# A change to a kernel

A Trainium2 kernel in raw Bass. Each change is traced through the code before it is run; then its result is given, and at the end why.

## The inputs

From the reference program:

~~~python
D_MODEL = 1024
BATCH = 1
SEQ = 256
DEPTH = 1
D_MIX = D_MODEL
D_POOL = D_MIX // 2
D_ATTN = D_MIX - D_POOL
POOL_WINDOWS = (2, 4, 8, 16)
N_POOL_GROUPS = len(POOL_WINDOWS)
POOL_GROUP_DIM = D_POOL // N_POOL_GROUPS
HEAD_DIM = 64
N_HEADS = D_ATTN // HEAD_DIM
DILATION_PAIRS = ((128, 1), (512, 4), (2048, 16))
Q_BLOCK = 128
D_PROJ_IN = D_POOL + 3 * D_ATTN
D_FF = 2816
N_MOD = 9
EPS = 1e-6
DEPTH_2 = 2
N_MIXERS = 2
N_HEADS_2 = D_MODEL // HEAD_DIM
MIX_WIDTH = N_HEADS_2 * HEAD_DIM
N_KV_A = max(1, N_HEADS_2 // 8)
N_KV_B = max(1, N_HEADS_2 // 4)
WINDOW = 128
MOBA_BLOCK = 256
MOBA_TOPK = 3
MOBA_Q_CHUNK = 16
ROPE_THETA = 10000.0
NORM_EPS = 1e-5
NEG = -1e30
N_LAYERS_A = (DEPTH_2 + 1) // 2
N_LAYERS_B = DEPTH_2 // 2
IN_A = 2 * MIX_WIDTH + 2 * N_KV_A * HEAD_DIM
IN_B = 2 * MIX_WIDTH + 2 * N_KV_B * HEAD_DIM
_drawn_inputs = setup_inputs
def setup_inputs(seed=0):
    out = dict(first_inputs(seed))
    for name, value in second_inputs(seed + 1).items():
        if name != "x":
            out[name + "_2"] = value
    return out
def setup_inputs(seed=0):
    import zlib
    import numpy as np
    out = dict(_drawn_inputs(seed))
    spreads = {}
    factors = {'b_ada': 2.69,
     'g_ffn1': 7.367,
     'g_mix': 4.872,
     'pool_scale': 5.284,
     'g_ffn2': 7.279,
     'norm_g_2': 8.0,
     'sinks_a_2': 5.317,
     'final_g_2': 2.943}
    for name, (base, spread) in spreads.items():
        noise = np.random.default_rng([zlib.crc32(name.encode()), seed]).standard_normal(out[name].shape)
        drawn = base * np.exp(spread * noise) if base else spread * noise
        out[name] = jnp.asarray(drawn.astype(out[name].dtype))
    for name, factor in factors.items():
        out[name] = (out[name] * factor).astype(out[name].dtype)
    return out
~~~

## The kernel

This version passes the check below. Parts that the changes do not touch are left out, as marked.

~~~python
from contextlib import ExitStack
import numpy as np
import concourse.bass as bass
from concourse import mybir
F32 = mybir.dt.float32
F32R = mybir.dt.float32r
ALU = mybir.AluOpType
ACT = mybir.ActivationFunctionType
AX_X = mybir.AxisListType.X
P = 128
S = 256
D = 1024
DC = D // P
F = 2816
UC = 256
UNIT = DC * UC
FB = F // UC
NS = 3
HD = 64
NEG = -1e30
EPS1, EPS2 = 1e-6, 1e-5
# ... lines 22 to 26 left out
C_COS, C_SIN, C_COUNT, C_END = 1792, 2048, 2304, 2368
def shape_constants():
# ... lines 29 to 46 left out
    out[:, C_SIN:C_SIN + S] = np.sin(ang)
    for g in range(4):
        w = 2 ** (g + 1)
# ... lines 50 to 55 stand in the diff
    plans = {}
    for name in ("pool", "window", "causal"):
# ... lines 58 to 69 left out
        for what in order:
# ... lines 71 to 73 left out
            if kind in ("U", "K", "V", "KV", "Q", "Z", "W"):
                st.update(job=True, p=p, first=p == first_job)
                if kind == "Q":
# ... lines 77 to 82 stand in the diff
                    y += 1
# ... lines 84 to 107 left out
        for st, after in zip(steps, steps[1:]):
# ... lines 109 to 116 left out
ADA_SLOT = {a: 1 if 9 <= a < 20 else a % 2 for a in range(MOD_START, MOD_UNITS)}
# ... lines 118 to 128 left out
FFN_NORM = (0, 2)
RESIDUAL = {1: 0, 2: 1, 3: 2, 5: 3}
def build(nc, x, c, w_ada, b_ada, g_ffn1, w1_gate, w1_up, w1_down, g_mix, w_in, w_pool, pool_scale, w_out,
          g_ffn2, w2_gate, w2_up, w2_down, g_final, norm_g_2, w_in_a_2, sinks_a_2, w_in_b_2, w_out_2,
          final_g_2, shape_consts, out):
    with ExitStack() as ctx:
        def sb(name, shape, dt=F32):
            return ctx.enter_context(nc.sbuf_tensor(name, shape, dt))
        def sem(name):
            return ctx.enter_context(nc.semaphore(name))
# ... lines 139 to 143 left out
        hT = sb("hT", [P, DC, S])
        tmp = sb("tmp", [P, 4, S + 8])
        pw = sb("pw", [P, 2, S + 8])
        nhi = sb("nhi", [P, DC, S], F32R)
        nlo = sb("nlo", [P, DC, S], F32R)
        sq = sb("sq", [P, 4, S])
        tn = sb("tn", [P, 4, S])
        std = sb("std", [P, S])
        rstd = sb("rstd", [P, S])
# ... lines 153 to 155 left out
        kraw = sb("kraw", [P, 2, S])
# ... lines 157 to 159 left out
        vv = sb("vv", [P, 2, 512])
# ... lines 161 to 164 left out
        og = sb("og", [P, 2, S])
        yhi = sb("yhi", [P, DC, S], F32R)
        ylo = sb("ylo", [P, DC, S], F32R)
        consts = sb("consts", [P, C_END])
        ones = sb("ones", [P, P])
        wpool = sb("wpool", [P, 4, P])
        biasT = sb("biasT", [P, 72])
        gainT = sb("gainT", [P, 60])
        cpad = sb("cpad", [P, DC, 32])
        mod = sb("mod", [P, 72])
        coefA = sb("coefA", [P, 3, DC])
        gate_h = sb("gate_h", [P, 2, DC])
        sinks = sb("sinks", [P, 16])
# ... lines 178 to 183 stand in the diff
        esink = sb("esink", [P, 4, 2])
# ... lines 185 to 187 left out
        acc = [ctx.enter_context(nc.psum_tensor(f"acc{i}", [P, 512], F32)) for i in range(4)]
        sc = [ctx.enter_context(nc.psum_tensor(f"sc{i}", [P, 512], F32)) for i in range(2)]
        tp0 = ctx.enter_context(nc.psum_tensor("tp0", [P, 512], F32))
        stat = ctx.enter_context(nc.psum_tensor("stat", [P, 512], F32))
# ... lines 192 to 195 left out
        ss_ps = stat[:, 0:S]
        mod1_ps, mod2_ps, mod3_ps = stat[:, S:S + 4], sc[0][:, 0:4], acc[3][:, 0:4]
        row_ps = acc[0:2]
# ... lines 199 to 211 stand in the diff
        hid_lo = [hlo, ylo[:, 0:2]]
# ... lines 213 to 215 left out
        landed = [sem(f"landed{s}") for s in range(NS)]
# ... lines 217 to 228 left out
        set_done = sem("set_done")
        rows_t = sem("rows_t")
        gains_done = sem("gains_done")
# ... lines 232 to 236 left out
        mod_done = sem("mod_done")
        res_done = sem("res_done")
        sq_done = sem("sq_done")
# ... lines 240 to 245 stand in the diff
        silu_done = sem("silu_done")
# ... lines 247 to 250 left out
        job_done = sem("job_done")
# ... lines 252 to 288 left out
        in_w = {"pool": by_chunk(w_in[0]), "window": by_chunk(w_in_a_2[0]), "causal": by_chunk(w_in_b_2[0])}
        out_w = {"pool": by_chunk(w_out[0]), "window": by_chunk(w_out_2[0]), "causal": by_chunk(w_out_2[1])}
        first_col = {"pool": dict(U=0, Q=512, K=1024, V=1536), "window": dict(Q=0, KV=1024, Z=1280),
# ... lines 292 to 300 stand in the diff
            return local % 2, kv, HD * v
        @block.sync
        def _(sp):
            def load_unit(u, view, add=0, reps=None):
                if u >= NS or reps is not None:
                    sp.wait_ge(lo_done, u - NS + 1 + (3 * reps if reps is not None else 0))
                sp.dma_start(raw[:, u % NS, :].rearrange("p (c n) -> p c n", c=view.shape[1]),
                             view).then_inc(landed[u % NS], 16)
# ... lines 309 to 390 left out
        def _(pool):
            steps = [0]
            def link(ins):
                steps[0] += 1
                ins.then_inc(pool_step, 1)
                pool.wait_ge(pool_step, steps[0])
# ... lines 397 to 400 left out
            def add_squares(k):
                for m in range(1, 4):
                    pool.wait_ge(sq_done, DC * k + m + 1)
                    if m > 1:
                        pool.wait_ge(sqs_done, 3 * (k - 1) + m - 1)
                    first = sq[:, 0] if m == 1 else std[:, :]
                    nc.gpsimd.tensor_tensor(std[:, :], first, sq[:, m], ALU.add).then_inc(sqs_done, 1)
# ... lines 408 to 443 left out
            for st in PLANS["pool"]:
# ... lines 445 to 448 left out
                elif st["kind"] == "SC":
                    for h in range(max(2, 4 * st["i"]), 4 * st["i"] + 4):
                        bias(h)
# ... lines 452 to 459 stand in the diff
                if u >= UNITS:
                    return
                n = 16 * (u // NS + 1)
                act.wait_ge(landed[u % NS], n + 16 * reps if reps is not None else n)
                nc.scalar.activation(whi[:, u % NS], raw[:, u % NS], ACT.Copy).then_inc(hi_done, 1)
            def squares(k, chunks=range(DC)):
                for m in chunks:
                    act.wait_ge(res_done, DC * k + m + 1)
                    if m >= 4:
                        if k == 0:
                            act.wait_ge(ss_done, m - 3)
                        else:
                            act.wait_ge(sqs_done, 3 * (k - 1) + max(m - 4, 1))
                    nc.scalar.activation(sq[:, m % 4], hT[:, m], ACT.Square).then_inc(sq_done, 1)
            def load_exp():
                nc.scalar.activation(junk[:, 6:7], tiny[:, 0:1], ACT.Exp)
            def load_sqrt(n):
# ... lines 477 to 505 stand in the diff
                elif kind == "Z":
# ... lines 507 to 516 left out
                if kind == "Z" or (kind == "Q" and st["next"]["kind"] == "TPV") or (kind == "V" and st["next"]["kind"] == "SC"):
                    return
# ... lines 519 to 526 stand in the diff
                    for src in range(2):
                        if st["mixer"] == "window":
                            to, of = kd[64 * half:64 * half + 64, src], kraw[64 * src:64 * src + 64, 0]
                        else:
# ... lines 531 to 536 stand in the diff
                    s = h % 4
                    act.wait_ge(nm_done, h + 1)
                    if st["mixer"] == "window":
                        head = st["local"] + n
                        nc.scalar.activation(esink[:, s], nm[:, s], ACT.Exp, bias=sinks[:, head:head + 1])
                    for b, (lo, up) in enumerate(((0, P), (P, SW))):
                        ins = nc.scalar.activation(prob[:, s, lo:up], prob[:, s, lo:up], ACT.Exp,
                                                   bias=nm[:, s, b:b + 1], accum_out=den[:, s, b:b + 1])
# ... lines 545 to 559 left out
            def mixer(name):
                before = None
                for st in PLANS[name]:
# ... lines 563 to 591 left out
                    elif st["kind"] in ("OUTB", "OUT"):
# ... lines 593 to 595 left out
                        else:
                            k = MIX_NORM[name] + 1
# ... lines 598 to 604 stand in the diff
            def ffn(f):
                base, n0 = FFN_UNIT[f], FB * f
                done = (FB * 3 - 1) * f
                def silu(i, reps=None):
                    add = reps if reps is not None else 0
                    if n0 + i > 0:
                        act.wait_ge(hid_done, n0 + i + add)
# ... lines 612 to 638 left out
                high(u + 3 * n + 4)
# ... lines 640 to 646 stand in the diff
            act.dma_start(rowsB[24:32, :], g_final.rearrange("(k p) -> k p", p=P)).then_inc(rows_in, 16)
            act.wait_ge(gains_done, 2)
            act.wait_ge(set_done, 4)
            nc.scalar.activation(cpad[:, :, 0], gainT[:, 52:60], ACT.Silu).then_inc(c_done, 1)
# ... lines 651 to 657 stand in the diff
            high(1)
            high(2)
# ... lines 660 to 663 left out
            high(FFN_UNIT[0] + 3 * FB + 2)
            mixer("pool")
            deviation(2)
# ... lines 667 to 683 stand in the diff
            for j in range(4):
# ... lines 685 to 691 left out
            nc.scalar.activation(fst[:, 1], fst[:, 0], ACT.Sqrt, bias=tiny[:, 1:2], scale=1.0 / D).then_inc(fstd_done, 1)
        @block.vector
        def _(dve):
            steps = [0]
            def link(ins):
                steps[0] += 1
                ins.then_inc(dve_step, 1)
                dve.wait_ge(dve_step, steps[0])
            def low(u, reps=None):
                if u >= UNITS:
                    return
                dve.wait_ge(hi_done, u + 1 + (3 * reps if reps is not None else 0))
                nc.vector.tensor_tensor(wlo[:, u % NS], raw[:, u % NS], whi[:, u % NS].bitcast(F32),
                                        ALU.subtract).then_inc(lo_done, 1)
            def residual(k, chunks=range(DC)):
                for m in chunks:
                    dve.wait_ge(delta, DC * RESIDUAL[k] + 2 * (m // 2) + 2)
                    bank = acc[m // 2] if k in (1, 3) else out_acc[RESIDUAL[k]][m // 2]
                    upd = bank[:, (m % 2) * S:(m % 2 + 1) * S]
                    if k == 5:
                        ins = nc.vector.tensor_tensor(hT[:, m], upd, hT[:, m], ALU.add)
                    else:
                        gate = mod[:, 40 + m:41 + m] if k == 2 else gate_h[:, k // 2, m:m + 1]
                        ins = nc.vector.scalar_tensor_tensor(out=hT[:, m], in0=upd, scalar=gate, in1=hT[:, m],
                                                             op0=ALU.mult, op1=ALU.add)
                    ins.then_inc(res_done, 1)
            def inverse_deviation(k):
# ... lines 719 to 743 stand in the diff
                slot = macc_slot(a)
                last = max([n for n in range(a) if (n % 2 if n < MOD_START else macc_slot(n)) == slot], default=-1)
                if last >= 0:
                    dve.wait_ge(mod_cols, last + 1 + add)
                nc.vector.tensor_reduce(macc[:, slot], ada[:, slot].rearrange("p c n -> p n c"), AX_X,
                                        ALU.add).then_inc(macc_done, 1)
            def mod_out(a, count=2, reps=None):
# ... lines 751 to 757 stand in the diff
            def coefficient(k, lo=0, up=8):
# ... lines 759 to 761 left out
            def copy_row(n):
# ... lines 763 to 765 left out
                nc.vector.tensor_copy(macc[:, n % 2], row_ps[n % 2][:, 0:UC]).then_inc(macc_done, 1)
# ... lines 767 to 800 left out
            def rope(st):
                one = st["mixer"] == "window" and st["kind"] == "ROTK"
                dve.wait_ge(job_out, st["p"] + 1)
                if st["r"]:
# ... lines 805 to 811 stand in the diff
                    a, b, co, si = rope_c, rope_s, cos2, sin2
                    to = kraw[:, :, :] if st["kind"] == "ROTK" else qT[:, :, :]
                nc.vector.tensor_tensor(a, src, co, ALU.mult).then_inc(dve_step, 1)
# ... lines 815 to 817 left out
                nc.vector.tensor_tensor(to, a, b, ALU.add).then_inc(rope_done, 1)
            def masked_max(st, n):
                h = st["h"] + n
                s = h % 4
                dve.wait_ge(sc_done, h + 1)
                if st["mixer"] == "pool":
                    dve.wait_ge(alibi_done, h + 1)
                    mask = alibi[:, h % 2]
                else:
                    at = C_WIN if st["mixer"] == "window" else C_CAUSAL
                    mask = consts[:, at:at + SW]
                for b, (lo, up) in enumerate(((0, P), (P, SW))):
                    ins = nc.vector.tensor_tensor_reduce(out=prob[:, s, lo:up], in0=sc[h % 2][:, lo:up],
                                                         in1=mask[:, lo:up], scale=1.0, scalar=NEG,
                                                         op0=ALU.add, op1=ALU.max, accum_out=mx[:, s, b:b + 1])
                ins.then_inc(sm_read, 1)
                dve.wait_ge(sm_read, h + 1)
                if st["mixer"] == "window":
                    head = st["local"] + n
                    nc.vector.tensor_scalar(nm[:, s], mx[:, s], sinks[:, head:head + 1], -1.0, ALU.max,
                                            ALU.mult).then_inc(nm_done, 1)
                else:
                    nc.vector.tensor_scalar(nm[:, s], mx[:, s], -1.0, None, ALU.mult).then_inc(nm_done, 1)
# ... lines 841 to 851 left out
            def outputs(st):
                for n in range(2):
# ... lines 854 to 865 left out
                    nc.vector.tensor_tensor(ylo[:, ch], og[:, g % 2], yhi[:, ch].bitcast(F32),
                                            ALU.subtract).then_inc(ylo_done, 1)
            def mixer(name):
                before, query = None, None
                for st in PLANS[name]:
# ... lines 871 to 876 stand in the diff
                        rope(st)
                        if kind == "ROTQ":
                            low(query["u"] + NS)
                    elif kind == "SC":
                        masked_max(st, 0)
# ... lines 882 to 891 stand in the diff
                            divide(st, 1)
                        masked_max(st, 3)
# ... lines 894 to 904 stand in the diff
                        copy_late_row(st["i"])
# ... lines 906 to 911 stand in the diff
                nc.vector.scalar_tensor_tensor(out=sz[:, :, :], in0=sz[:, :, :], scalar=1.0, in1=pair, op0=ALU.add,
                                               op1=ALU.mult).then_inc(z_done, 1)
            def ffn(f):
# ... lines 915 to 917 left out
                def hidden_product(i, reps=None):
                    add = reps if reps is not None else 0
# ... lines 920 to 957 left out
                low(u + 3)
                dve.wait_ge(ffn_used, 3 * n + done + 4)
# ... lines 960 to 967 stand in the diff
                    mod_out(34)
                    dve.wait_ge(mod_done, MOD_UNITS)
                    link(nc.vector.tensor_scalar(gate_h[:, 1], mod[:, 64:72], 0.5, None, ALU.mult))
# ... lines 971 to 977 stand in the diff
                    mod_out(19, 1)
                    dve.wait_ge(mod_done, 20)
                    link(coefficient(1))
# ... lines 981 to 987 stand in the diff
            dve.wait_ge(c_done, 1)
# ... lines 989 to 994 stand in the diff
# ... lines 995 to 1009 left out
            dve.wait_ge(mod_done, 32)
            link(coefficient(2))
# ... lines 1012 to 1023 stand in the diff
            nc.vector.tensor_reduce(fst[:, 0], fss[:, :, :], AX_X, ALU.add).then_inc(fsum_done, 1)
# ... lines 1025 to 1033 left out
        def _(pe):
            mm = nc.tensor.matmul
# ... lines 1036 to 1039 left out
            def sum_squares(k, m, first, last=False):
                if m is None:
                    pe.wait_ge(sqs_done, 3 * k)
                else:
                    pe.wait_ge(sq_done, DC * k + m + 1)
                src = std[:, :] if m is None else sq[:, m % 4]
                mm(ss_ps, ones[:, :], src, start=first, stop=last).then_inc(ss_done, 1)
            def sums_within(k, n):
                if n == 6:
                    sum_squares(k, None, True)
                elif n == 7:
                    sum_squares(k, 4, False)
                    sum_squares(k, 5, False)
            def sums_after(k):
                sum_squares(k, 6, False)
                sum_squares(k, 7, False, True)
            def mod_sum(a, to, reps=None):
                pe.wait_ge(macc_done, a + 1 + (reps if reps is not None else 0))
                slot = macc_slot(a)
                for n in range(2):
                    ins = mm(to[:, n:n + 1], macc[:, slot, n * P:(n + 1) * P], ones[:, 0:1],
                             start=True, stop=True)
                ins.then_inc(mod_cols, 1)
# ... lines 1063 to 1086 left out
            def project(bank, slot, k=None, chunks=(0, 1), over=range(DC)):
                hi, lo = rows8(whi, slot), rows8(wlo, slot)
                order = [(m, ch) for m in chunks for ch in range(DC)]
                if k is not None:
                    order = [(m, ch) for ch in over for m in chunks]
                for m, ch in order:
                    if k is not None and m == 0:
                        pe.wait_ge(nlo_done, DC * tnum[k] + ch + 1)
                    at = slice(m * P, (m + 1) * P)
                    ins = split_product(bank[:, m * S:(m + 1) * S], hi[:, ch, at], lo[:, ch, at],
                                        nhi[:, ch], nlo[:, ch], ch == 0 and (k is None or m == 0), ch == DC - 1)
                return ins
            def project_rows(bank, slot, col, width, at0):
                hi, lo = rows8(whi, slot), rows8(wlo, slot)
                for b in range(2):
                    for ch in range(DC):
                        tok = slice(b * P, (b + 1) * P)
                        to = bank[:, at0 + b * width:at0 + (b + 1) * width]
# ... lines 1105 to 1110 left out
            def job(st):
                kind, p = st["kind"], st["p"]
                if p >= 2:
                    pe.wait_ge(job_out, p - 1)
# ... lines 1115 to 1120 stand in the diff
                    for n in range(2):
                        g = 2 * st["i"] + n
                        ins = mm(bank[:, n * S:(n + 1) * S], wpool[:, g], tmp[:, g, 8:8 + S], start=True, stop=True)
                    ins.then_inc(job_done, 1)
# ... lines 1125 to 1130 left out
                if kind == "V":
                    ins = project_rows(bank, u % NS, 0, UC, 0)
# ... lines 1133 to 1138 stand in the diff
                        pe.wait_ge(macc_done, 29)
                        pe.wait_ge(mod_done, 28)
                    transposes(st["next"], 0)
# ... lines 1142 to 1153 stand in the diff
                    pe.wait_ge(rope_done, st["r"])
                if st["h_before"]:
                    pe.wait_ge(sm_read, st["h_before"])
                if st["kind"] == "ROTK" and st["mixer"] == "window":
                    mm(rot_ps[:, 0:S], rotation, kraw[:, 0], start=True, stop=True).then_inc(rot_done, 1)
# ... lines 1159 to 1186 left out
            def values(st, pair):
                h, g = st["h"] + 2 * pair, st["g"] + pair
# ... lines 1189 to 1194 stand in the diff
                    mm(to[64 * n:64 * n + 64, 0:S], vv[:, 0, cols[n]:cols[n] + HD], probT[:, n, 0:S], start=True,
# ... lines 1196 to 1241 left out
            def out_step(st, before):
# ... lines 1243 to 1276 left out
                if kind == "OUTB":
                    out_product(st, 0, 0, late, False, True).then_inc(delta, 1)
                    out_product(st, 0, 1, late, False, True).then_inc(delta, 1)
                else:
                    if j >= 2:
# ... lines 1282 to 1288 stand in the diff
                    kind = st["kind"]
                    if st.get("job"):
# ... lines 1291 to 1305 left out
                    elif kind == "MOD":
                        ps = mod3_ps
                        if st["i"] == 30:
                            pe.wait_ge(sm_read, st["h"])
                            ps = mod2_ps
# ... lines 1311 to 1314 left out
            def ffn(f):
# ... lines 1316 to 1356 left out
                for start, end in ((1, FB - 1),) if f == 0 else ((1, 3), (3, FB - 1)):
                    with pe.Fori(start, end) as j:
# ... lines 1359 to 1363 left out
                        if f == 0:
                            pe.wait_ge(mod_done, 9 + j)
                            mod_sum(9, mod1_ps[:, 0:2], reps=j)
# ... lines 1367 to 1385 stand in the diff
                    late_rows(22)
            pe.wait_ge(consts_in, 16)
            pe.wait_ge(rows_in, 128)
            nc.tensor.transpose(sc[0][:, 0:72], rowsA, ident[0:72, 0:72]).then_inc(rows_t, 1)
            nc.tensor.transpose(sc[0][:, 128:188], rowsB, ident[0:60, 0:60]).then_inc(rows_t, 1)
# ... lines 1391 to 1409 left out
            pe.wait_ge(tables_in, 16)
# ... lines 1411 to 1420 stand in the diff
def y_chunk(st, n):
    return st["local"] // 2 + n + (4 if st["mixer"] == "pool" else 0)
# ... lines 1423 to 1425 left out
        for st in PLANS[name]:
# ... lines 1427 to 1449 left out
~~~

## The check

Each version is built for the chip and then run in the instruction-level simulator with its race detector on. The run must end, and the outputs must be finite and agree with the reference within bounds. A version can fail by a data race, a semaphore race, a deadlock, NaN or inf, wrong values, a read of memory that it has not written, or a refusal by the build. The simulator fills memory that was never written with NaN and refuses most reads of bytes that still belong to an earlier tile.

## Change 1, to the kernel above

~~~diff
--- before.py
+++ after.py
@@ -50,6 +50,7 @@
         out[:, C_COUNT + 16 * g:C_COUNT + 16 * (g + 1)] = w / np.minimum(np.arange(16) + 1, w)
     return out
 MIX_NORM = {"pool": 1, "window": 4, "causal": 5}
+STAT = {4: 3, 5: 4}
 def mixer_plan():
     u, p, r, h, g, y, z = 3 * FB, 0, 0, 0, 0, 0, 0
     mods = MOD_START
@@ -77,6 +78,8 @@
                     q = p
                 p += 1
                 st["zs"] = z if kind == "Z" and i else 0
+                st["z"] = z
+                st["rcol"] = name != "pool" and kind == "Q" and i == 0
                 z += kind == "Z"
                 if kind == "W":
                     st["y"] = y
@@ -178,6 +181,8 @@
         fgain = sb("fgain", [P, D])
         tiny = sb("tiny", [P, 4])
         junk = sb("junk", [P, 8])
+        norm_cols = sb("norm_cols", [P, 3, DC])
+        rcol = sb("rcol", [P, 2])
         mx = sb("mx", [P, 4, 2])
         nm = sb("nm", [P, 4, 2])
         den = sb("den", [P, 4, 2])
@@ -199,13 +204,16 @@
         late_row_ps = tp0
         pair_ps = [tp0, acc[2], acc[3], sc[1]]
         rope_c, rope_s = tn[:, 0:2], tn[:, 2:4]
+        cos_r, sin_r, rstd3 = sq[:, 0], sq[:, 1], sq[:, 2]
+        rcol_ps = stat[:, S + 8:S + 10]
+        plain_sq = [tmp[:, m, 0:S] for m in range(4)] + [pw[:, m, 0:S] for m in range(2)] + [og[:, m] for m in range(2)]
         rowsA = kd[0:72, 0, 0:P]
         rowsB = kd[0:60, 1, 0:P]
         ident = consts[:, C_IDENT:C_IDENT + P]
         rotation = consts[:, C_ROT:C_ROT + P]
-        cos2 = consts[:, C_COS:C_COS + S].unsqueeze(1).to_broadcast([P, 2, S])
-        sin2 = consts[:, C_SIN:C_SIN + S].unsqueeze(1).to_broadcast([P, 2, S])
-        cos1, sin1 = consts[:, C_COS:C_COS + S], consts[:, C_SIN:C_SIN + S]
+        cos2 = cos_r.unsqueeze(1).to_broadcast([P, 2, S])
+        sin2 = sin_r.unsqueeze(1).to_broadcast([P, 2, S])
+        rstd2 = rstd[:, :].unsqueeze(1).to_broadcast([P, 2, S])
         silu_g = tmp[:, 0:2, 0:S]
         hidden = tmp[:, 2:4, 0:S]
         hid_hi = [hhi, yhi[:, 0:2]]
@@ -240,6 +248,16 @@
         sqs_done = sem("sqs_done")
         ss_done = sem("ss_done")
         std_done = sem("std_done")
+        cols_done = sem("cols_done")
+        root_done = sem("root_done")
+        rstd_done = sem("rstd_done")
+        rcol_sum = sem("rcol_sum")
+        rcol_done = sem("rcol_done")
+        zr_done = sem("zr_done")
+        plain_done = sem("plain_done")
+        plain_sums = sem("plain_sums")
+        plain_mm = sem("plain_mm")
+        plain_std = sem("plain_std")
         t_done = sem("t_done")
         nhi_done = sem("nhi_done")
         nlo_done = sem("nlo_done")
@@ -292,9 +310,11 @@
                      "causal": dict(Q=0, K=1024, V=1280, Z=1536)}
         gain_col = {0: 0, 1: 8, 2: 16, 3: 24, 4: 32, 5: 40}
         def norm_gain(k, m):
-            return coefA[:, k, m:m + 1] if k < 3 else gainT[:, gain_col[k] + m:gain_col[k] + m + 1]
+            return coefA[:, k, m:m + 1]
         def norm_shift(k, m):
-            return mod[:, 24 * k + m:24 * k + m + 1] if k < 3 else tiny[:, 2:3]
+            return mod[:, 24 * k + m:24 * k + m + 1]
+        def input_gain(k, m):
+            return norm_cols[:, 0, m:m + 1] if k == 4 else gainT[:, gain_col[5] + m:gain_col[5] + m + 1]
         def head_place(mixer, local):
             kv = {"pool": local // 2, "window": local // 8, "causal": local // 4}[mixer]
             v = {"pool": local, "window": local // 8, "causal": local // 4}[mixer]
@@ -452,8 +472,14 @@
             add_squares(2)
             for a in range(32, MOD_UNITS):
                 product(a)
-            for k in range(3, 6):
-                add_squares(k)
+            add_squares(3)
+            pool.wait_ge(plain_done, DC)
+            for m in range(1, DC):
+                ins = nc.gpsimd.tensor_tensor(plain_sq[0], plain_sq[0], plain_sq[m], ALU.add)
+                if m < DC - 1:
+                    link(ins)
+            ins.then_inc(plain_sums, 1)
+            add_squares(4)
         @block.scalar
         def _(act):
             def high(u, reps=None, by=None):
@@ -477,29 +503,52 @@
                 nc.scalar.activation(junk[:, n:n + 1], tiny[:, 0:1], ACT.Sqrt)
             def deviation(k):
                 act.wait_ge(ss_done, DC + 5 * k)
-                eps = tiny[:, 0:1] if k <= 3 else tiny[:, 1:2]
+                eps = tiny[:, 0:1] if k < 3 else tiny[:, 3:4] if k == 3 else tiny[:, 1:2]
                 nc.scalar.activation(std[:, :], ss_ps, ACT.Sqrt, bias=eps, scale=1.0 / D).then_inc(std_done, 1)
+            def input_high(k, chunks=range(DC)):
+                for m in chunks:
+                    act.wait_ge(res_done, DC * (3 if k == 4 else 5) + m + 1)
+                    nc.scalar.activation(nhi[:, m], hT[:, m], ACT.Copy, scale=input_gain(k, m)).then_inc(nhi_done, 1)
+                    if m >= 4:
+                        act.wait_ge(sqs_done, 3 * (STAT[k] - 1) + max(m - 4, 1))
+                    if k == 4:
+                        nc.scalar.activation(sq[:, m % 4], hT[:, m], ACT.Square,
+                                             scale=norm_cols[:, 2, m:m + 1]).then_inc(sq_done, 1)
+                    else:
+                        nc.scalar.activation(sq[:, m % 4], hT[:, m], ACT.Square).then_inc(sq_done, 1)
             def norm_high(k, chunks=range(DC)):
                 for m in chunks:
                     act.wait_ge(t_done, DC * tnum[k] + m + 1)
                     nc.scalar.activation(nhi[:, m], tn[:, m % 4], ACT.Identity,
                                          bias=norm_shift(k, m)).then_inc(nhi_done, 1)
             def job(st):
-                act.wait_ge(job_done, st["p"] + 1)
+                kind, i, mixer = st["kind"], st["i"], st["mixer"]
+                if kind == "Z":
+                    act.wait_ge(zr_done, st["z"] + 1)
+                else:
+                    act.wait_ge(job_done, st["p"] + 1)
                 bank = acc[st["p"] % 2]
                 pair = bank[:, :].rearrange("p (b n) -> p b n", b=2)
-                kind, i, mixer = st["kind"], st["i"], st["mixer"]
                 if kind == "U":
                     ins = nc.scalar.activation(tmp[:, 2 * i:2 * i + 2, 8:8 + S], pair, ACT.Copy)
                 elif kind == "K":
                     to = kd[:, 2 * i:2 * i + 2] if mixer == "pool" else kraw[:, :, :]
                     ins = nc.scalar.activation(to, pair, ACT.Copy)
+                elif kind == "V" and mixer == "pool":
+                    ins = nc.scalar.activation(vv[:, :, UC * i:UC * (i + 1)], pair, ACT.Copy)
                 elif kind == "V":
-                    ins = nc.scalar.activation(vv[:, :, UC * i:UC * (i + 1)], pair, ACT.Copy)
+                    act.wait_ge(rcol_done, 2)
+                    for b in range(2):
+                        ins = nc.scalar.activation(vv[:, b, UC * i:UC * (i + 1)], pair[:, b], ACT.Copy,
+                                                   scale=rcol[:, b:b + 1])
                 elif kind == "KV":
                     nc.scalar.activation(kraw[:, 0], bank[:, 0:S], ACT.Copy)
-                    ins = nc.scalar.activation(vv[:, :, 0:P], bank[:, S:2 * S].rearrange("p (b n) -> p b n", b=2),
-                                               ACT.Copy)
+                    high(st["u"] + NS)
+                    deviation(STAT[4])
+                    act.wait_ge(rcol_done, 1)
+                    for b in range(2):
+                        ins = nc.scalar.activation(vv[:, b, 0:P], bank[:, S + b * P:S + (b + 1) * P], ACT.Copy,
+                                                   scale=rcol[:, b:b + 1])
                 elif kind == "Q":
                     ins = nc.scalar.activation(qT[:, :, :] if mixer == "pool" else qraw[:, :, :], pair, ACT.Copy,
                                                scale=SCALE)
@@ -519,8 +568,11 @@
                 if kind == "W":
                     act.wait_ge(job_out, st["p"] + 1)
                     nc.scalar.activation(yhi[:, 2 * i:2 * i + 2], kraw[:, :, :], ACT.Copy).then_inc(yhi_done, 1)
-                else:
+                elif kind != "KV":
                     high(st["u"] + NS)
+                if kind == "K" and mixer == "causal":
+                    deviation(STAT[5])
+                    load_exp()
             def duplicate(st):
                 act.wait_ge(rope_done, st["r"] + 1)
                 for half in range(2):
@@ -531,6 +583,10 @@
                             to, of = kd[64 * half:64 * half + 64, src::2], kraw[64 * src:64 * src + 64, :]
                         ins = nc.scalar.activation(to, of, ACT.Copy)
                 ins.then_inc(kd_done, 1)
+                if st["mixer"] == "window":
+                    act.wait_ge(plain_mm, 1)
+                    nc.scalar.activation(std[:, :], ss_ps, ACT.Sqrt, bias=tiny[:, 0:1], scale=1.0 / D).then_inc(plain_std, 1)
+                    load_exp()
             def softmax(st, heads=range(4)):
                 for n in heads:
                     h = st["h"] + n
@@ -598,7 +654,10 @@
                             act.wait_ge(delta, DC * RESIDUAL[k] + 2 * j + 2)
                             if j == 0:
                                 load_sqrt(k)
-                            squares(k, range(2 * j, 2 * j + 2))
+                            if name == "pool":
+                                squares(k, range(2 * j, 2 * j + 2))
+                            else:
+                                input_high(5, range(2 * j, 2 * j + 2))
                         if j < 3 or name == "causal":
                             high(st["u"] + NS)
                     before = st
@@ -640,7 +699,12 @@
                 act.wait_ge(ffn_used, 3 * n + done + 5)
                 high(u + 3 * n + 5)
                 load_sqrt(FFN_NORM[f] + 1)
-                squares(FFN_NORM[f] + 1)
+                if f == 0:
+                    squares(1)
+                else:
+                    input_high(4)
+                    for m in range(DC):
+                        nc.scalar.activation(plain_sq[m], hT[:, m], ACT.Square).then_inc(plain_done, 1)
             for at, g in ((8, g_mix), (16, g_ffn2), (32, norm_g_2), (48, pool_scale)):
                 rows = g.rearrange("a (k p) -> (a k) p", p=P)
                 act.dma_start(rowsB[at:at + rows.shape[0], :], rows).then_inc(rows_in, 16)
@@ -651,7 +715,10 @@
             load_sqrt(0)
             squares(0)
             deviation(0)
+            act.wait_ge(cols_done, 1)
+            nc.scalar.activation(norm_cols[:, 2], norm_cols[:, 1], ACT.Sqrt, bias=tiny[:, 1:2]).then_inc(root_done, 1)
             nc.scalar.activation(junk[:, 6:7], tiny[:, 0:1], ACT.Silu)
+            act.wait_ge(root_done, 1)
             norm_high(0, range(0, 6))
             high(0)
             norm_high(0, range(6, 8))
@@ -667,17 +734,9 @@
             norm_high(2)
             high(FFN_UNIT[1] + 2)
             ffn(1)
-            deviation(3)
             high(FFN_UNIT[1] + 3 * FB + 2)
-            squares(4)
-            deviation(4)
-            norm_high(4)
-            load_exp()
             act.wait_ge(late_in, 32)
             mixer("window")
-            deviation(5)
-            norm_high(5)
-            load_exp()
             high(PLANS["causal"][0]["u"] + 2)
             mixer("causal")
             load_sqrt(7)
@@ -719,25 +778,40 @@
                 dve.wait_ge(std_done, k + 1)
                 link(nc.vector.reciprocal(rstd[:, :], std[:, :]))
             def normalise(k):
-                if k > 0:
-                    inverse_deviation(k)
+                inverse_deviation(k)
                 for m in range(DC + 1):
                     if m < DC:
-                        if k == 3:
-                            nc.vector.scalar_tensor_tensor(out=hT[:, m], in0=hT[:, m], scalar=norm_gain(k, m),
-                                                           in1=rstd[:, :], op0=ALU.mult,
-                                                           op1=ALU.mult).then_inc(res_done, 1)
-                            continue
                         if m >= 4:
                             dve.wait_ge(nlo_done, DC * tnum[k] + m - 3)
                         nc.vector.scalar_tensor_tensor(out=tn[:, m % 4], in0=hT[:, m], scalar=norm_gain(k, m),
                                                        in1=rstd[:, :], op0=ALU.mult, op1=ALU.mult).then_inc(t_done, 1)
-                    if m > 0 and k != 3:
+                    if m > 0:
                         n = m - 1
                         dve.wait_ge(nhi_done, DC * tnum[k] + n + 1)
                         nc.vector.scalar_tensor_tensor(out=nlo[:, n], in0=tn[:, n % 4], scalar=norm_shift(k, n),
                                                        in1=nhi[:, n].bitcast(F32), op0=ALU.add,
                                                        op1=ALU.subtract).then_inc(nlo_done, 1)
+            def input_low(k, m):
+                dve.wait_ge(nhi_done, DC * tnum[k] + m + 1)
+                nc.vector.scalar_tensor_tensor(out=nlo[:, m], in0=hT[:, m], scalar=input_gain(k, m),
+                                               in1=nhi[:, m].bitcast(F32), op0=ALU.mult,
+                                               op1=ALU.subtract).then_inc(nlo_done, 1)
+            def token_scales(k):
+                dve.wait_ge(std_done, STAT[k] + 1)
+                nc.vector.reciprocal(rstd[:, :], std[:, :]).then_inc(rstd_done, 1)
+                dve.wait_ge(rstd_done, k - 3)
+                link(nc.vector.tensor_tensor(cos_r, consts[:, C_COS:C_COS + S], rstd[:, :], ALU.mult))
+                link(nc.vector.tensor_tensor(sin_r, consts[:, C_SIN:C_SIN + S], rstd[:, :], ALU.mult))
+            def token_column(k):
+                dve.wait_ge(rcol_sum, k - 3)
+                nc.vector.tensor_copy(rcol[:, :], rcol_ps).then_inc(rcol_done, 1)
+            def plain_inverse():
+                dve.wait_ge(plain_std, 1)
+                link(nc.vector.reciprocal(rstd3, std[:, :]))
+            def first_output(chunks):
+                for m in chunks:
+                    nc.vector.scalar_tensor_tensor(out=hT[:, m], in0=hT[:, m], scalar=gainT[:, gain_col[3] + m:gain_col[3] + m + 1],
+                                                   in1=rstd3, op0=ALU.mult, op1=ALU.mult).then_inc(res_done, 1)
             def reduce_products(a, reps=None):
                 add = reps if reps is not None else 0
                 dve.wait_ge(prod_done, products(a) + add)
@@ -751,7 +825,7 @@
                 n = 2 * count
                 dve.wait_ge(mod_cols, a + count + (reps if reps is not None else 0))
                 late = reps is None and 19 <= a
-                ps = (mod3_ps if late and 22 <= a < 30 else mod2_ps if late and a != 32 else mod1_ps)[:, 0:n]
+                ps = (mod3_ps if late and 22 <= a < 30 else mod2_ps if late and a < 32 else mod1_ps)[:, 0:n]
                 at = 2 * a if reps is None else reps * 2 + 2 * a
                 nc.vector.tensor_tensor(mod[:, bass.ds(at, n)], ps, biasT[:, bass.ds(at, n)],
                                         ALU.add).then_inc(mod_done, count)
@@ -805,7 +879,7 @@
                     dve.wait_ge(rope_done, st["r"])
                 if one:
                     src, ps = kraw[:, 0], rot_ps[:, 0:S]
-                    a, b, to, co, si = rope_c[:, 0], rope_s[:, 0], kraw[:, 0], cos1, sin1
+                    a, b, to, co, si = rope_c[:, 0], rope_s[:, 0], kraw[:, 0], cos_r, sin_r
                 else:
                     src = kraw[:, :, :] if st["kind"] == "ROTK" else qraw[:, :, :]
                     ps = rot_ps[:, :].rearrange("p (b n) -> p b n", b=2)
@@ -871,6 +945,10 @@
                     kind = st["kind"]
                     if kind == "Q":
                         query = st
+                        if st["rcol"]:
+                            token_column(MIX_NORM[name])
+                    if st.get("first") and name != "pool":
+                        token_scales(MIX_NORM[name])
                     if st.get("job"):
                         job(st)
                     elif kind in ("ROTK", "ROTQ"):
@@ -882,10 +960,12 @@
                         masked_max(st, 1)
                         if before["kind"] in ("Z", "V"):
                             divide(st, 0)
+                            if before["kind"] == "Z":
+                                scale_z(before)
                             divide(st, 1)
+                            masked_max(st, 2)
                             if before["kind"] == "Z":
                                 gate(before)
-                            masked_max(st, 2)
                         else:
                             divide(st, 0)
                             masked_max(st, 2)
@@ -894,11 +974,19 @@
                         divide(st, 2)
                         divide(st, 3)
                         low((before if before["kind"] in ("Z", "V") else query)["u"] + NS)
+                        if name == "window":
+                            if before["i"] == 0:
+                                plain_inverse()
+                            elif before["i"] < 3:
+                                first_output(range(4 * before["i"] - 4, 4 * before["i"]))
                     elif kind == "TPV":
                         outputs(st)
                     elif kind in ("OUTB", "OUT"):
                         if name != "causal":
                             residual(MIX_NORM[name] + 1, range(2 * st["i"], 2 * st["i"] + 2))
+                        if name == "window":
+                            input_low(5, 2 * st["i"])
+                            input_low(5, 2 * st["i"] + 1)
                         if st["i"] < 3 or name == "causal":
                             low(st["u"] + NS)
                     elif kind == "ROW":
@@ -906,6 +994,10 @@
                     elif kind == "MOD":
                         mod_out(st["i"])
                     before = st
+            def scale_z(st):
+                dve.wait_ge(job_done, st["p"] + 1)
+                pair = acc[st["p"] % 2][:, :].rearrange("p (b n) -> p b n", b=2)
+                nc.vector.tensor_tensor(pair, pair, rstd2, ALU.mult).then_inc(zr_done, 1)
             def gate(st):
                 dve.wait_ge(job_out, st["p"] + 1)
                 pair = acc[st["p"] % 2][:, :].rearrange("p (b n) -> p b n", b=2)
@@ -960,8 +1052,8 @@
                 hidden_product(n + 1)
                 hidden_low(n + 1, buf=1)
                 low(u + 4)
-                low(u + 5)
                 if f == 0:
+                    low(u + 5)
                     mod_out(9 + n, 1)
                     reduce_products(10 + n)
                 if f == 1:
@@ -971,7 +1063,15 @@
                 else:
                     dve.wait_ge(mod_done, 19)
                     link(nc.vector.tensor_scalar(gate_h[:, 0], mod[:, 16:24], 0.5, None, ALU.mult))
-                residual(FFN_NORM[f] + 1)
+                if f == 0:
+                    residual(1)
+                else:
+                    for m in range(DC):
+                        residual(3, (m,))
+                        if m:
+                            input_low(4, m - 1)
+                    input_low(4, DC - 1)
+                    low(u + 5)
                 if f == 0:
                     copy_late_row(20)
                     copy_late_row(21)
@@ -981,7 +1081,8 @@
                     mod_out(20)
             nc.vector.memset(tiny[:, 0:1], EPS1)
             nc.vector.memset(tiny[:, 1:2], EPS2)
-            nc.vector.memset(tiny[:, 2:3], 0.0).then_inc(set_done, 1)
+            nc.vector.memset(tiny[:, 2:3], 0.0)
+            nc.vector.memset(tiny[:, 3:4], EPS1 * EPS2).then_inc(set_done, 1)
             dve.wait_ge(rows_t, 2)
             nc.vector.tensor_copy(biasT[:, :], sc[0][:, 0:72]).then_inc(gains_done, 1)
             nc.vector.tensor_copy(gainT[:, :], sc[0][:, 128:188]).then_inc(gains_done, 1)
@@ -989,6 +1090,9 @@
             for m in range(DC):
                 dve.wait_ge(x_t, 2 * (m // 2) + 2)
                 nc.vector.tensor_copy(hT[:, m], acc[m // 2][:, (m % 2) * S:(m % 2 + 1) * S]).then_inc(res_done, 1)
+            dve.wait_ge(gains_done, 2)
+            nc.vector.tensor_tensor(norm_cols[:, 0], gainT[:, 24:32], gainT[:, 32:40], ALU.mult)
+            nc.vector.tensor_tensor(norm_cols[:, 1], gainT[:, 24:32], gainT[:, 24:32], ALU.mult).then_inc(cols_done, 1)
             copy_row(0)
             inverse_deviation(0)
             for i in range(4):
@@ -1012,12 +1116,10 @@
             normalise(2)
             low(FFN_UNIT[1] + 2)
             ffn(1)
-            normalise(3)
             low(FFN_UNIT[1] + 3 * FB + 2)
-            normalise(4)
             dve.wait_ge(late_in, 32)
+            dve.wait_ge(cols_done, 1)
             mixer("window")
-            normalise(5)
             low(PLANS["causal"][0]["u"] + 2)
             mixer("causal")
             dve.wait_ge(fss_done, 4)
@@ -1115,6 +1217,12 @@
                 if st["zs"]:
                     pe.wait_ge(z_done, st["zs"])
                 bank = acc[p % 2]
+                if st["mixer"] == "window" and (st["first"] or st["rcol"]):
+                    pe.wait_ge(res_done, DC * 3 + 2 * (p % 2) + 2)
+                elif st["mixer"] == "causal" and st["first"]:
+                    pe.wait_ge(res_done, DC * 5 + 6)
+                elif st["mixer"] == "causal" and kind == "V":
+                    pe.wait_ge(res_done, DC * 5 + 8)
                 if kind == "W":
                     pe.wait_ge(pooled, 2 * st["i"] + 2)
                     pe.wait_ge(wpool_in, 16)
@@ -1133,6 +1241,10 @@
                 elif kind == "KV":
                     project(bank, u % NS, k, chunks=(0,))
                     ins = project_rows(bank, u % NS, P, P, S)
+                elif st.get("rcol"):
+                    project(bank, u % NS, chunks=(0,))
+                    token_columns(MIX_NORM[st["mixer"]])
+                    ins = project(bank, u % NS, chunks=(1,))
                 elif kind == "Q" and st["next"]["kind"] == "TPV":
                     project(bank, u % NS, chunks=(0,))
                     if st["mixer"] == "pool":
@@ -1142,12 +1254,24 @@
                     transposes(st["next"], 1)
                     ins = project(bank, u % NS, chunks=(1,))
                 elif kind == "Z":
+                    if st["mixer"] == "window" and st["i"] == 0:
+                        pe.wait_ge(plain_sums, 1)
+                        pe.wait_ge(rcol_done, 1)
+                        mm(ss_ps, ones[:, :], plain_sq[0], start=True, stop=True).then_inc(plain_mm, 1)
                     project(bank, u % NS, chunks=(0,))
                     scores(st["next"], (0, 1))
                     ins = project(bank, u % NS, chunks=(1,))
                 else:
                     ins = project(bank, u % NS, k)
                 ins.then_inc(job_done, 1)
+                if st["first"] and st["mixer"] != "pool":
+                    for n, m in enumerate((None, 4, 5, 6, 7)):
+                        sum_squares(STAT[k], m, n == 0, n == 4)
+            def token_columns(k):
+                pe.wait_ge(rstd_done, k - 3)
+                for b in range(2):
+                    ins = mm(rcol_ps[:, b:b + 1], rstd[:, b * P:(b + 1) * P], ident[:, 0:1], start=True, stop=True)
+                ins.then_inc(rcol_sum, 1)
             def rotate(st):
                 pe.wait_ge(job_out, st["p"] + 1)
                 if st["r"]:
@@ -1189,6 +1313,8 @@
                 pe.wait_ge(pt_done, h + 2)
                 if g >= 2:
                     pe.wait_ge(og_done, g - 1)
+                if st["mixer"] == "window" and st["local"] == 0:
+                    pe.wait_ge(plain_std, 1)
                 to = o_ps[pair]
                 cols = [head_place(st["mixer"], st["local"] + 2 * pair + n)[2] for n in range(2)]
                 for n in range(2):
@@ -1282,7 +1408,8 @@
                         pe.wait_ge(res_done, DC * k + 2 * (j - 1))
                     for m in range(2):
                         out_product(st, j, m, range(DC), True, True).then_inc(delta, 1)
-                        sums_within(k, 2 * j + m)
+                        if k == 2:
+                            sums_within(k, 2 * j + m)
             def mixer(name):
                 before = None
                 for st in PLANS[name]:
@@ -1367,19 +1494,21 @@
                     if end == 3:
                         mod_sum(32, mod1_ps[:, 0:2])
                         mod_sum(33, mod1_ps[:, 2:4])
+                if f == 1:
+                    pe.wait_ge(mod_done, 34)
+                    mod_sum(34, mod1_ps[:, 0:2])
+                    mod_sum(35, mod1_ps[:, 2:4])
                 for m, ins in down(base + 32, FB - 1, buf=1):
                     ins.then_inc(delta, 1)
                     if f == 0 and m == 5:
                         mod_sum(19, mod2_ps[:, 0:2])
-                    if f == 1 and m == 1:
-                        mod_sum(34, mod2_ps[:, 0:2])
-                        mod_sum(35, mod2_ps[:, 2:4])
-                    sums_within(k + 1, m)
+                    if f == 0:
+                        sums_within(1, m)
                 if f == 0:
                     late_rows(20)
                     late_rows(21)
-                sums_after(k + 1)
                 if f == 0:
+                    sums_after(1)
                     pe.wait_ge(mod_done, 20)
                     mod_sum(20, mod2_ps[:, 0:2])
                     mod_sum(21, mod2_ps[:, 2:4])
@@ -1411,10 +1540,7 @@
             mixer("pool")
             sums_after(2)
             ffn(1)
-            for n, m in enumerate((4, 5, 6, 7, None)):
-                sum_squares(4, m, n == 0, n == 4)
             mixer("window")
-            sums_after(5)
             mixer("causal")
 tnum = {0: 0, 1: 1, 2: 2, 4: 3, 5: 4}
 z_pairs = {"window": 4, "causal": 12}
~~~

### Trace

1. The hunks, in diff order.
   - Plan: `STAT`, `st["z"]`, `st["rcol"]`.
   - SBUF: `norm_cols` (96 B) and `rcol` (8 B) are new. `cos_r`, `sin_r`, `rstd3` alias `sq[0..2]`. `plain_sq` aliases `tmp`, `pw`, `og`. `rcol_ps` is stat columns S+8, S+9.
   - Ten new semaphores.
   - Pool: `add_squares(3)`, a plain sum, `add_squares(4)`.
   - ACT: `input_high`, a deviation inside KV and K, `rcol` scales on V, `zr_done` before Z, a second square root in `duplicate`.
   - DVE: `input_low`, `token_scales`, `token_column`, `plain_inverse`, `first_output`, `scale_z`. `mod_out(34)` now reads `mod1_ps`.
   - PE: sums after a mixer's first job, `token_columns`, a plain sum in window Z0, new `res_done` waits. Modulation sums 34 and 35 move ahead of the last down product.

2. Algebra. The first output is y = h·g3/sqrt(mean h² + EPS1). Normalising y again gives h·g3·g4/sqrt(mean(g3²h²) + EPS2·mean h² + EPS1·EPS2). `norm_cols[:, 1]` is g3², and the root with bias `tiny[:, 1:2]` gives sqrt(g3² + EPS2). Squaring h with that scale gives (g3² + EPS2)h², and `tiny[:, 3:4]` holds EPS1·EPS2. The forms agree. Q and K take the token factor through `cos_r` and `sin_r`, V through `rcol`, Z through `rstd2`, so each projection is scaled once.

3. Semaphore counts.
   - `res_done`: x 8, residual(1) 16, residual(2) 24, residual(3) 32, `first_output` 40, residual(5) 48. `input_high(4)` waits 25..32 and `input_high(5)` waits 41..48.
   - `ss_done`: 8, 13, 18, 23, 28, against DC + 5k with k = 3 and 4. The plain product increments `plain_mm` instead.
   - `sqs_done`: three per set. For STAT 3, m = 4, 5, 6, 7 wait 7, 7, 8, 9. PE's None source waits 9, then 12.
   - `std_done`: 4 and 5, as `token_scales` asks. `nlo_done` follows `tnum` 3 and 4.
   - `set_done` still gets one increment from the group of `tiny` memsets.

4. Does `cos_r` overwrite squares PE still reads? `token_scales` waits `std_done`. ACT raised it after `ss_done` 23, the last of the five sums, so PE's reads are over. In the window OUT steps `input_high(5)` writes `sq[0]` only after `res_done` 41, which DVE raises after its last rope and after `first_output`. The aliases are ordered.

5. `std` and `ss_ps` are used twice in window. PE's plain product waits `rcol_done` 1. That follows `rcol_sum`, then `rstd_done`, then DVE's reciprocal reading `std`, and before that ACT's read of `ss_ps`. So neither PE's write of stat nor ACT's second write of `std` meets an open read. `values` for local 0 waits `plain_std`, which covers an `o_ps` lying in stat. The Trainium skill's PSUM page asks for guarding by bank × quadrant rather than by address; DVE's read of `rcol_ps` shares the stat bank and is covered by that same `rcol_done` wait.

6. `plain_sq`. ACT writes it after `input_high(4)`, so after `res_done` 32 and the last down product. `silu_g` and `hidden` have been consumed by then. Pool waits `plain_done` 8 and links each in-place add except the last, which carries `plain_sums`. `og` is rewritten only in `outputs`, which depends on `values` and so on `plain_std`. `first_output` rewrites `hT` after `plain_std`, so ACT's squares have read it.

7. `rcol`. The product of `rstd[:, b*P:(b+1)*P]` with `ident[:, 0:1]` yields rstd[0, token] on the token's partition. The ones product made all rows equal, so this is right. Each is a one-shot group, and the five sums in stat have closed before them, so cleared bits harm nothing.

8. Modulation sums. For a = 34 `mod_out` now picks `mod1_ps`, and PE writes there after `mod_done` 34, so after `mod_out(32)` has read the same columns. DVE reads 34 before residual(3). The next stat write follows window's first job, which waits `res_done` 26 or more. The places of `mod_out(32)` and of the reductions for 34 and 35 are left out.

9. Banks at job starts. Window's first job and its `rcol` job wait 24 + 2(p%2) + 2, exactly the residual pair that reads `acc[p % 2]`. `low(u + 5)` for f = 1 moves behind the residuals. It prepares base+34, while the last down uses base+32, so no cycle forms there. Causal waits 46 before K and 48 before V; `out_acc` is left out. K's own product also waits `nlo_done` for all eight chunks before it ends, so later jobs are covered.

10. Can window's start lock? ACT in KV calls `high(st["u"] + NS)` first, then waits `ss_done`, which PE raises straight after KV. DVE's `token_scales` follows, PE's Q runs `token_columns`, DVE copies, and ACT resumes. This needs Q planned before ROTK. The order list is left out; calling Q's wait the second `acc` bank fits that order. `duplicate` raises `kd_done` before it waits `plain_mm`, so PE's Z0 can reach its scores.

11. Can `scale_z` lock? ACT's Z job waits `zr_done`, and DVE raises it after `divide(st, 0)`, which needs head 0's softmax. If ACT ran Z before any softmax, this would be a cycle. ACT's mixer body is left out. `softmax(st, heads=...)` takes a head subset, which allows head 0 first, and `scale_z` sits right behind `divide(st, 0)`, so it fits a split after head 0. Nothing printed closes the cycle.

12. Can causal V lock? ACT waits `rcol_done` 2 and only then calls `high(st["u"] + NS)`. `token_column(5)` sits at DVE's Q step. The `res_done` wait on V suggests V is the second job. If DVE's V job calls `low` for that unit at once, DVE would wait `hi_done` and never reach Q. DVE's job body and the plan order are left out. KV hoists its `high` and V does not, so this suspicion stays open.

13. Operands. `scale_z` reads one PSUM and one SBUF tensor and writes fp32 to PSUM, which VectorE may do. The Trainium skill's ScalarE page allows a [128,1] pointer scale. `norm_cols` is written under `cols_done` and `root_done` before `input_high(4)`. A `normalise(0)`, if one is called, would repeat the reciprocal and only recompute the same value.

14. Weighing. The counts, algebra and aliases all close. What remains is a possible deadlock, first through causal V's late `high`, next through Z behind `divide(st, 0)`; both depend on omitted lines. The riskiest new access is the second use of `std` and `ss_ps`, closed by `pe.wait_ge(rcol_done, 1)`. The forecast is a pass, with deadlock as the main alternative.

Verdict before the run: it passes the check (chance of passing: 64 in 100).

### Result

The version deadlocked.

~~~text
DeadlockException: Deadlock detected!
simulate(): machine quiescent with 19 timeline(s) still parked — deadlock:
  core 0 I-1141: parked on SemWait { wait: SyncWait { sync_type: semaphore, id: 138, ant_name: Some("rcol_done"), wait_mode: sem_ge_imm, wait_value: Some(2), wait_reg: None }, receive_overhead_ns: 8 }
  core 0 I-2334: parked on SemWait { wait: SyncWait { sync_type: semaphore, id: 103, ant_name: Some("hi_done"), wait_mode: sem_ge_imm, wait_value: Some(96), wait_reg: None }, receive_overhead_ns: 7 }
[cut]
~~~

## Trying a fix

Step 12 found it. ScalarE's `rcol_done` 2 wait is causal V's; the vector wait, `hi_done` 96, is `low(95)`, likely V's unit 92 plus `NS`. The remaining waits are cut. A repair can hoist V's `high` before the column wait, as KV does, and call it once.

~~~diff
--- before.py
+++ after.py
@@ -538,4 +538,5 @@
                     ins = nc.scalar.activation(vv[:, :, UC * i:UC * (i + 1)], pair, ACT.Copy)
                 elif kind == "V":
+                    high(st["u"] + NS)
                     act.wait_ge(rcol_done, 2)
                     for b in range(2):
@@ -569,5 +570,5 @@
                     act.wait_ge(job_out, st["p"] + 1)
                     nc.scalar.activation(yhi[:, 2 * i:2 * i + 2], kraw[:, :, :], ACT.Copy).then_inc(yhi_done, 1)
-                elif kind != "KV":
+                elif kind != "KV" and (kind != "V" or mixer == "pool"):
                     high(st["u"] + NS)
                 if kind == "K" and mixer == "causal":
~~~

V's `job_done` wait already frees the weight slot, so `high` can run first. DVE then finishes `low(95)` and reaches `token_column(5)`; PE's Q needs only K's `job_out`. The total of `hi_done` is unchanged and pool V keeps its call. Window already ran past its Z jobs. The remaining risk is a wait in left-out causal steps, or a race or wrong values that the deadlock hid; a pass is still likelier. Chance of passing: 80 in 100.

The patched version passed the check.

The run confirms that the wait cycle is gone and that outputs and races pass; it was not run on a chip. The line that calls `low(95)` in DVE's V job is left out; that it stands before `token_column(5)` is inferred from the wait on `hi_done` 96, and the pass after moving only V's `high` bears it out. The patch cures the fault with one `high` call per V job. It gives up V's copy, and so its `job_out`, ahead of `high`'s wait on `landed`. The forecast's "PE's Q needs only K's `job_out`" is false: `token_columns` inside Q also has `pe.wait_ge(rstd_done, k - 3)`, already met by `token_scales`.

## Why change 1 failed

The deciding rule is that engine queues run in order, so a cycle of waits between two of them never clears; it comes from the code and the message. Before the change, V's copy had no wait on the token column, so its late `high` was harmless. The Trainium skill's page on debugging hangs lists unsatisfiable semaphore waits as a hang cause, so a chip would hang too (not run).

The trace in hindsight. Step 12 described the very cycle, then left the suspicion open, and step 14 forecast a pass, with no check that the plan or DVE's job avoided it.

Printed code could have pressed it further. The `res_done` waits of `DC * 5 + 6` for the first causal job and `DC * 5 + 8` for V point to V as the second job, as step 12 itself noted. The initial `low(PLANS["causal"][0]["u"] + 2)` prepares the third causal unit and no later one, so DVE has to prepare more as the jobs go on. KV's hoisted `high` shows an order that V lacked.

Step 14's "The counts, algebra and aliases all close" gave no ground to outweigh an open wait cycle.

Step 11's suspicion, Z behind `divide(st, 0)`, is no fault: the same lines stand in the patched version, which ran to the end.

To carry over. When a change adds a wait in front of an engine's prefetch step, find where the other engine signals it and check that no wait on that same prefetch stands earlier in that engine's order. Check each mixer's job order separately, since a placement that works after KV can lock after V.
